# A change to a kernel

A Trainium2 kernel in Tile. Each change is traced through the code before it is run; then its result is given, and at the end why.

## The inputs

From the reference program:

~~~python
D_MODEL = 1024
BATCH = 1
SEQ = 1024
DEPTH = 1
DEC_BATCH = 1
DEC_SEQ = 32
PAST_LEN = 256
CHUNK = 64
N_BRANCH = 4
W_BR = D_MODEL
W_A = W_BR
W_B = W_BR
W_C = W_BR
H_D = 8
DK = D_MODEL // H_D
DV = W_BR // H_D
W_QK = H_D * DK
W_D = H_D * DV
K_A = 3
K_B = 4
H_B = 8
BW_B = W_B // H_B
K_C = 31
K_D = 4
LRU_C = 8.0
ALPHA = (2 * DEPTH) ** 0.25
BETA_INIT = (8 * DEPTH) ** -0.25
LN_EPS = 1e-5
RMS_EPS = 1e-6
L2_EPS = 1e-6
OFF_A = 0
OFF_B = OFF_A + 4 * W_A
OFF_C = OFF_B + 2 * W_B
OFF_D = OFF_C + 3 * W_C
OFF_DZ = OFF_D + 2 * W_QK + W_D
OFF_DA = OFF_DZ + W_D
OFF_DB = OFF_DA + H_D
OFF_G = OFF_DB + H_D
N_IN = OFF_G + N_BRANCH * D_MODEL
kernel_name = 'hybrid_streaming_encoder_step'
f32 = jnp.float32
_first_inputs = setup_inputs
_narrow_inputs = setup_inputs
~~~

The reference program's inputs, by name, type and shape:

~~~text
x_prompt: float32 [1, 1024, 1024]
x_sample: float32 [1, 32, 1024]
state_conv_a: float32 [1, 1, 2, 1024]
state_conv_b: float32 [1, 1, 3, 1024]
state_lru: float32 [1, 1, 1024]
state_conv_c: float32 [1, 1, 30, 1024]
state_conv_d: float32 [1, 1, 3, 3072]
state_delta: float32 [1, 1, 8, 128, 128]
ln_in_g: float32 [1024]
ln_in_b: float32 [1024]
w_in: float32 [1, 1024, 17424]
b_gate: float32 [1, 4, 1024]
a_conv_w: float32 [1, 3, 1024]
b_conv_w: float32 [1, 4, 1024]
b_conv_b: float32 [1, 1024]
b_wx: float32 [1, 8, 128, 128]
b_bx: float32 [1, 8, 128]
b_wa: float32 [1, 8, 128, 128]
b_ba: float32 [1, 8, 128]
b_lambda: float32 [1, 1024]
c_conv_w: float32 [1, 31, 1024]
c_conv_b: float32 [1, 1024]
c_ln_g: float32 [1, 1024]
c_ln_b: float32 [1, 1024]
d_conv_w: float32 [1, 4, 3072]
d_a_log: float32 [1, 8]
d_dt_bias: float32 [1, 8]
d_norm_g: float32 [1, 128]
w_branch: float32 [1, 4, 1024, 1024]
w_out: float32 [1, 1024, 1024]
ln_g: float32 [1, 1024]
ln_b: float32 [1, 1024]
~~~

## The kernel

This version passes the check below.

~~~python
from contextlib import ExitStack
import numpy as np
import concourse.bass as bass
import concourse.tile as tile
from concourse import mybir
from concourse._compat import with_exitstack
F32 = mybir.dt.float32
F32R = mybir.dt.float32r
AF = mybir.ActivationFunctionType
OP = mybir.AluOpType
PSUM = bass.MemoryType.PSUM
DRAM = bass.MemoryType.DRAM
D = 1024
KT = 8
TP = 1024
TS = 32
T = TP + TS
NCH = 3
CW = 352
H = 8
ALPHA = 2.0 ** 0.25
LN_EPS = 1e-5
RMS_EPS = 1e-6
L2_EPS = 1e-6
OFF_A = 0
OFF_B = 4 * D
OFF_C = 6 * D
OFF_D = 9 * D
OFF_DZ = 12 * D
OFF_DA = 13 * D
OFF_G = OFF_DA + 16
M_A, M_B, M_C, M_D, M_DZ, M_G, M_AB = 0, 32, 48, 72, 96, 104, 136
NM = 137
_COLS = [("ln_in_g", 8, 1), ("ln_in_b", 8, 1), ("a_w", 8, 3), ("b_w", 8, 4), ("b_b", 8, 1), ("bx", 8, 1),
         ("ba", 8, 1), ("lam", 8, 1), ("c_w", 8, 31), ("c_b", 8, 1), ("c_g", 8, 1), ("c_bb", 8, 1),
         ("d_w", 24, 4), ("d_g", 1, 1), ("bg", 32, 1), ("lru", 8, 1), ("h_a", 8, 2), ("h_b", 8, 3), ("h_d", 24, 3)]
COL = {}
NCOL = 0
for _n, _t, _k in _COLS:
    COL[_n] = (NCOL, _k)
    NCOL += _t * _k
@with_exitstack
def encoder_step(ctx: ExitStack, tc: tile.TileContext, I, O):
    nc = tc.nc
    act, dve, pool, pe, sp = nc.scalar, nc.vector, nc.gpsimd, nc.tensor, nc.sync
    const = ctx.enter_context(tc.tile_pool(name="const", bufs=1))
    xpool = ctx.enter_context(tc.tile_pool(name="xp", bufs=1))
    wpool = ctx.enter_context(tc.tile_pool(name="wp", bufs=2))
    wk = ctx.enter_context(tc.tile_pool(name="wk", bufs=2))
    mmp = ctx.enter_context(tc.tile_pool(name="mm", bufs=6, space=PSUM))
    auxp = ctx.enter_context(tc.tile_pool(name="aux", bufs=2, space=PSUM))
    dram = ctx.enter_context(tc.tile_pool(name="scratch", bufs=1, space=DRAM))
    def aux(shape=(128, 4, 128)):
        return auxp.tile(list(shape), F32, name="aux")
    cols = const.tile([128, NCOL], F32)
    tri = const.tile([128, 3, 128], F32)
    ident, upper, ones = tri[:, 0, :], tri[:, 1, :], tri[:, 2, :]
    rows = const.tile([128, 2, 8], F32)
    def bcast(src, n, m):
        return bass.AP(tensor=src.tensor, offset=src.offset, ap=[[0, 128], [m, n], [1, m]])
    def col(name, t, i=0):
        c0, k = COL[name]
        j = c0 + t * k + i
        return cols[:, j:j + 1]
    def colr(name, t):
        c0, k = COL[name]
        return cols[:, c0 + t * k:c0 + (t + 1) * k]
    st_a = const.tile([128, 2, 8, 2], F32)
    st_b = const.tile([128, 2, 8, 3], F32)
    st_d = const.tile([128, 2, 24, 3], F32)
    st_l = const.tile([128, 2, 8], F32)
    xh = xpool.tile([128, KT, T], F32R)
    xl = xpool.tile([128, KT, T], F32R)
    d_x = dram.tile([9, 128, D], F32)
    d_gc = dram.tile([72, 128], F32)
    d_ab = dram.tile([3, 128, 1024], F32)
    d_xy = dram.tile([3, 2, 128, 1024], F32)
    d_g = {n: dram.tile([18, 128, 4, 128], F32, name=f"d_{n}") for n in ("k", "qd", "ke", "r", "a", "pt")}
    d_o = dram.tile([8, 128, T], F32)
    d_ct = dram.tile([9, 128, D], F32)
    d_cn = dram.tile([8, 128, T], F32)
    d_y = dram.tile([8, 128, T], F32)
    d_mix = dram.tile([8, 128, T], F32)
    def tok(t):
        return (128 if t < 8 else TS), slice(t * 128, t * 128 + (128 if t < 8 else TS))
    def ev():
        return wk.tile([128, T], F32, name="ev", bufs=6)
    def cs(c):
        return slice(c * CW, (c + 1) * CW)
    queues = {}
    class Queue:
        def __init__(self, rate):
            self.rate, self.acc, self.items = rate, 0.0, []
        def step(self):
            if not self.items:
                self.acc = 0.0
                return
            self.acc += self.rate
            while self.acc >= 1.0 and self.items:
                self.acc -= 1.0
                if next(self.items[0], self) is self:
                    self.items.pop(0)
        def drain(self):
            while self.items:
                for _ in self.items.pop(0):
                    pass
    def queue(name, rate):
        queues[name] = Queue(rate)
        return queues[name]
    def bg():
        for q in queues.values():
            q.step()
    def wsplit(src, p=None):
        p = p or wpool
        raw = wpool.tile([128, KT, 128], F32, name="wr")
        sp.dma_start(raw, src)
        hi = p.tile([128, KT, 128], F32R, name="wh", bufs=2 if p is wpool else 3)
        act.copy(hi, raw)
        lo = p.tile([128, KT, 128], F32R, name="wl", bufs=2 if p is wpool else 3)
        dve.tensor_sub(lo, raw, hi.bitcast(F32))
        return hi, lo
    def wsplit_ab(src, p=None):
        raw = wpool.tile([128, KT, 128], F32, name="wr")
        sp.dma_start(raw, src)
        hi = wpool.tile([128, KT, 128], F32R, name="wh")
        act.copy(hi, raw)
        dve.tensor_sub(hi[:, :, 16:32], raw[:, :, 0:16], hi[:, :, 0:16].bitcast(F32))
        return hi, None
    class Job:
        def __init__(self, src, evict, done=None, rhs=None, split=wsplit, before=None, kouter=False):
            self.src, self.evict, self.done, self.rhs, self.split = src, evict, done, rhs or XR, split
            self.before, self.kouter, self.w = before, kouter, None
        def load(self, p=None):
            if self.w is None:
                self.w = self.split(self.src, p)
        def products(self):
            hi, lo = self.w
            if lo is None:
                return ((hi, 0), (hi, 1))
            return ((hi, 0), (hi, 1), (lo, 0))
        def chunk(self, c):
            ps = mmp.tile([128, 512], F32, name="mm")
            todo = [(w, self.rhs[r], k) for w, r in self.products() for k in range(KT)]
            for n, (w, r, k) in enumerate(todo):
                pe.matmul(ps[:, :CW], lhsT=w[:, k, :], rhs=r(k)[:, cs(c)], start=(n == 0), stop=(n == len(todo) - 1))
            self.evict(c, ps[:, :CW])
        def all_chunks(self):
            pss = [mmp.tile([128, 512], F32, name="mm") for _ in range(NCH)]
            todo = [(w, self.rhs[r], k) for k in range(KT) for w, r in self.products()]
            for n, (w, r, k) in enumerate(todo):
                for c in range(NCH):
                    pe.matmul(pss[c][:, :CW], lhsT=w[:, k, :], rhs=r(k)[:, cs(c)], start=(n == 0), stop=(n == len(todo) - 1))
            for c in range(NCH):
                self.evict(c, pss[c][:, :CW])
    XR = (lambda k: xh[:, k, :], lambda k: xl[:, k, :])
    def run(jobs, after=None):
        for i, j in enumerate(jobs):
            j.load()
            nxt = jobs[i + 1] if i + 1 < len(jobs) else after
            if nxt is not None:
                nxt.load()
            if j.before:
                j.before()
            if j.kouter:
                j.all_chunks()
            else:
                for c in range(NCH):
                    j.chunk(c)
                    bg()
            if j.done:
                j.done()
    def layer_stats(small, xt, r):
        st = small.tile([128, 2, 6], F32, name="bnst")
        for i in range(2):
            dve.bn_stats(st[r, i], xt[r, i * 512:(i + 1) * 512])
        mv = small.tile([128, 2], F32, name="mv")
        dve.bn_aggr(mv[r], st[r])
        rs = small.tile([128, 1], F32, name="rs")
        dve.tensor_scalar(rs[r], mv[r, 1:2], LN_EPS, None, op0=OP.add)
        act.activation(rs[r], rs[r], AF.Sqrt)
        dve.reciprocal(rs[r], rs[r])
        return mv[r, 0:1], rs[r]
    def pieces(c):
        return ((0, CW, 0),) if c < 2 else ((0, 320, 0), (320, 32, 1))
    def pad_tile(K1, hist, p, name):
        t = p.tile([128, 1116 if K1 == 30 else 1062], F32, name=name, bufs=2)
        pool.memset(t[:, 0:K1], 0.0)
        if K1 == 30:
            sp.dma_start(t[:, K1 + 1024:2 * K1 + 1024], hist)
        else:
            pool.tensor_copy(t[:, K1 + 1024:2 * K1 + 1024], hist)
        return t
    def pad_at(t, K1, c, o, n, late):
        a = c * CW + o + K1 * (1 + late)
        return t[:, a:a + n]
    def new_state(dst, i, t, K1):
        pool.tensor_copy(dst[:, 0, i, :], t[:, 1024:1024 + K1])
        pool.tensor_copy(dst[:, 1, i, :], t[:, 1056 + K1:1056 + 2 * K1])
    def conv(pad, K, name, ci, out, bias, acc):
        K1 = K - 1
        W = 1056 + K1
        acc = acc[:, 0:W]
        act.activation(acc, pad[:, 0:W], AF.Identity, scale=col(name, ci, 0), bias=bias)
        yield
        for i in range(1, K1):
            dve.scalar_tensor_tensor(acc, pad[:, i:i + W], col(name, ci, i), acc, op0=OP.mult, op1=OP.add)
            yield
        for a, o, n in ((0, 0, 1024), (K1 + 1024, 1024, 32)):
            dve.scalar_tensor_tensor(out[:, o:o + n], pad[:, a + K1:a + K1 + n], col(name, ci, K1), acc[:, a:a + n], op0=OP.mult, op1=OP.add)
    def short_conv(pad, K, name, ci, out, bias=0.0, p=None, accn="acc"):
        acc = (p or p1).tile([128, 1062], F32, name=accn, bufs=2 if p else 1)
        for _ in conv(pad, K, name, ci, out, bias, acc):
            pass
    p1c = ctx.enter_context(ExitStack())
    p1 = p1c.enter_context(tc.tile_pool(name="p1", bufs=2))
    sm = p1c.enter_context(tc.tile_pool(name="sm", bufs=1))
    def softplus(out, x, shape):
        t, s, z = (sm.tile(shape, F32, name=n) for n in ("sp_t", "sp_s", "sp_z"))
        act.activation(t, x, AF.Abs)
        act.activation(t, t, AF.Exp, scale=-1.0)
        dve.tensor_scalar(s, t, 2.0, None, op0=OP.add)
        dve.reciprocal(s, s)
        dve.tensor_mul(s, s, t)
        dve.tensor_mul(z, s, s)
        dve.tensor_scalar(t, z, 1.0 / 17, 1.0 / 15, op0=OP.mult, op1=OP.add)
        for d in (13, 11, 9, 7, 5, 3, 1):
            dve.tensor_mul(t, t, z)
            dve.tensor_scalar(t, t, 1.0 / d, None, op0=OP.add)
        dve.scalar_tensor_tensor(s, s, 2.0, t, op0=OP.mult, op1=OP.mult)
        dve.scalar_tensor_tensor(out, x, 0.0, s, op0=OP.max, op1=OP.add)
    abT = {}
    def ab_job():
        def evict(c, ps):
            if c == 0:
                abT[0] = ev()
            act.copy(abT[0][:32, cs(c)], ps[0:32])
        return Job(I["w_in"][M_AB], evict, decays, split=wsplit_ab)
    ab = sm.tile([128, 9, 16], F32)
    beta, ga, gc, eks, egc, kss, qss, cb, c1, c2 = (
        sm.tile([128, 9, 8], F32, name=n) for n in ("beta", "ga", "gc", "eks", "egc", "kss", "qss", "cb", "c1", "c2"))
    gend = sm.tile([128, 9, 8], F32)
    nea = sm.tile([128, 8], F32)
    def decays():
        pool.memset(ab, 0.0)
        pool.memset(gc, 0.0)
        pool.memset(kss, 1.0)
        pool.memset(qss, 1.0)
        ps = aux([128, 9, 32])
        for t in range(9):
            L, ts = tok(t)
            pe.transpose(ps[:L, t, :], abT[0][:32, ts], ident[:32, :32])
        for r, t in ((slice(0, 128), slice(0, 8)), (slice(0, TS), slice(8, 9))):
            act.copy(ab[r, t], ps[r, t, 0:16])
            dve.tensor_add(ab[r, t], ab[r, t], ps[r, t, 16:32])
        act.activation(beta, ab[:, :, 8:16], AF.Sigmoid)
        act.activation(nea, rows[:, 0], AF.Exp)
        dve.tensor_scalar(nea, nea, -1.0, None, op0=OP.mult)
        dve.tensor_add(ga, ab[:, :, 0:8], rows[:, None, 1, :].to_broadcast([128, 9, 8]))
        softplus(ga, ga, [128, 9, 8])
        dve.tensor_mul(ga, ga, nea[:, None, :].to_broadcast([128, 9, 8]))
        gp_, gs_ = ga[:, 0:8], ga[:TS, 8]
        ps = aux([128, 2, 9, 8])
        pe.matmul(ps[:, 0, 0:8], lhsT=upper, rhs=gp_, start=True, stop=True)
        pe.matmul(ps[:TS, 0, 8], lhsT=upper[:TS, :TS], rhs=gs_, start=True, stop=True)
        pe.matmul(ps[:, 1, 0:8], lhsT=ones, rhs=gp_, start=True, stop=True)
        pe.matmul(ps[:, 1, 8], lhsT=ones[:TS, :], rhs=gs_, start=True, stop=True)
        act.copy(gc[:, 0:8], ps[:, 0, 0:8])
        act.copy(gc[:TS, 8], ps[:TS, 0, 8])
        act.copy(gend, ps[:, 1])
        dve.tensor_sub(eks, gend, gc)
        act.activation(eks, eks, AF.Exp)
        act.activation(egc, gc, AF.Exp)
        act.activation(gend, gend, AF.Exp)
        gcT, gsT = ev()[:64, 0:128], ev()[:8, 0:TS]
        ps = aux([128, 2, 128])
        pe.matmul(ps[:64, 0, :], lhsT=gp_, rhs=upper, start=True, stop=True)
        pe.matmul(ps[:8, 1, :TS], lhsT=gs_, rhs=upper[:TS, :TS], start=True, stop=True)
        act.copy(gcT, ps[:64, 0, :])
        act.copy(gsT, ps[:8, 1, :TS])
        sp.dma_start(d_gc[0:64], gcT)
        sp.dma_start(d_gc[64:72, 0:TS], gsT)
    qkv_t = {}
    def qkv_job(j, h, early=False):
        i = j * 8 + h
        s = {}
        def evict(c, ps):
            if c == 0:
                s["p"] = pad_tile(3, colr("h_d", i), wk if early else p1, "padc" if early else "pad")
            for o, n, late in pieces(c):
                act.copy(pad_at(s["p"], 3, c, o, n, late), ps[:, o:o + n])
        def done():
            new_state(st_d, i, s["p"], 3)
            o = ev()
            short_conv(s["p"], 4, "d_w", i, o)
            act.activation(o, o, AF.Silu)
            qkv_t[j, h] = o
            if j == 2:
                qa.items.append(gdn_a(h))
                if h % 4 == 3:
                    qa.items.append(base(h // 4, 128))
                if h == 7:
                    qa.items.append(base(2, 8))
        return Job(I["w_in"][M_D + i], evict, done)
    def bc(a, n=128):
        return a[:, :, None].to_broadcast([a.shape[0], a.shape[1], n])
    def gt(name, bufs=1):
        return gp.tile([128, 4, 128], F32, name=name, bufs=bufs)
    def gdn_a(h):
        hg, h4 = divmod(h, 4)
        kT, qT, vT = (qkv_t.pop((j, h)) for j in (1, 0, 2))
        groups = [(0, 4, 128), (4, 4, 128), (8, 1, TS)]
        def put(name, t, c0, n, L, p=128):
            dst = d_g[name][hg * 9 + c0:hg * 9 + c0 + n, :p, h4, :L]
            sp.dma_start(dst.rearrange("c p n -> p c n"), t)
        def tv(t, c0, n, L):
            return t[:, c0 * 128:c0 * 128 + n * L].rearrange("p (c n) -> p c n", c=n)
        for c0, n, L in groups:
            put("k", tv(kT, c0, n, L), c0, n, L)
            cr = slice(c0, c0 + n)
            junk = gp.tile([128, 128], mybir.dt.bfloat16, name="junk")
            for src, dst in ((kT, kss), (qT, qss)):
                ps = aux()
                for c in range(n):
                    pe.transpose(ps[:L, c, :], tv(src, c0, n, L)[:, c, :], ident)
                for c in range(n):
                    act.activation(junk[:L], ps[:L, c, :], AF.Square, accum_out=dst[:L, c0 + c, h:h + 1])
                if src is kT:
                    ke = gt("st", 2)
                    dve.tensor_mul(ke[:L, :n], ps[:L, :n], bc(eks[:L, cr, h]))
                    put("ke", ke[:L, :n], c0, n, 128, L)
                yield
        r2 = gp.tile([128, 9], F32, name="r2")
        dve.tensor_scalar(r2, kss[:, :, h], L2_EPS, None, op0=OP.add)
        dve.reciprocal(r2, r2)
        dve.tensor_mul(cb[:, :, h], r2, beta[:, :, h])
        dve.scalar_tensor_tensor(c2[:, :, h], cb[:, :, h], -1.0, egc[:, :, h], op0=OP.mult, op1=OP.mult)
        act.activation(r2, r2, AF.Sqrt)
        dve.tensor_mul(c1[:, :, h], r2, beta[:, :, h])
        for c0, n, L in groups:
            cr = slice(c0, c0 + n)
            Gb = gt("Gb")
            src = d_gc[c0 * 8 + h:c0 * 8 + h + 1, 0:L]
            sp.dma_start(Gb[:, :n, :L], bass.AP(tensor=src.tensor, offset=src.offset, ap=[[0, 128], [8 * 128, n], [1, L]]))
            E = gt("E", 1)
            for c in range(n):
                dve.tensor_scalar(E[:L, c, :L], Gb[:L, c, :L], gc[:L, c0 + c, h:h + 1], None, op0=OP.subtract)
            act.activation(E[:L, :n, :L], E[:L, :n, :L], AF.Abs)
            act.activation(E[:L, :n, :L], E[:L, :n, :L], AF.Exp, scale=-1.0)
            EU = gt("EU")
            pool.affine_select(EU[:L, :n, :L], E[:L, :n, :L], pattern=[[0, n], [1, L]], compare_op=OP.is_ge, fill=0.0, base=0, channel_multiplier=-1)
            act.activation(Gb[:, :n, :L], Gb[:, :n, :L], AF.Exp)
            dve.tensor_mul(Gb[:, :n, :L], Gb[:, :n, :L], tv(qT, c0, n, L))
            put("qd", Gb[:, :n, :L], c0, n, L)
            ps = aux()
            for c in range(n):
                pe.transpose(ps[:L, c, :], tv(vT, c0, n, L)[:, c, :], ident)
            R = gt("st", 2)
            dve.tensor_mul(R[:L, :n], ps[:L, :n], bc(c1[:L, cr, h]))
            put("r", R[:L, :n], c0, n, 128, L)
            yield
            ps = aux()
            for c in range(n):
                kc = tv(kT, c0, n, L)[:, c, :]
                pe.matmul(ps[:L, c, :L], lhsT=kc, rhs=kc, start=True, stop=True)
            A = gt("st", 2)
            for c in range(n):
                dve.scalar_tensor_tensor(A[:L, c, :L], ps[:L, c, :L], cb[:L, c0 + c, h:h + 1], E[:L, c, :L], op0=OP.mult, op1=OP.mult)
            if L == 128:
                put("a", A, c0, n, L)
                dst = d_ab[hg].rearrange("(h c k) (i j) -> h k i c j", h=4, c=8, k=4, i=32)
                for k in range(4):
                    r = slice(32 * k, 32 * k + 32)
                    sp.dma_start(dst[h4, k, :, cr], A[r, :, r])
            else:
                sp.dma_start(d_ab[2, h].rearrange("(i j) -> i j", i=32), A[:L, 0, :L])
            yield
            ps = aux()
            for c in range(n):
                pe.matmul(ps[:L, c, :L], lhsT=tv(kT, c0, n, L)[:, c, :], rhs=tv(qT, c0, n, L)[:, c, :], start=True, stop=True)
            PT = gt("st", 2)
            dve.tensor_mul(PT[:L, :n, :L], ps[:L, :n, :L], EU[:L, :n, :L])
            put("pt", PT[:L, :n, :L], c0, n, L, L)
            yield
    ready = set()
    def base(g, P):
        a = gp.tile([128, 32, 32], F32, name="ba")[:P]
        x = gp.tile([128, 32, 32], F32, name="bx")[:P]
        tmp = gp.tile([128, 256], F32, name="bt")[:P]
        sp.dma_start(a, d_ab[g, :P].rearrange("p (i j) -> p i j", i=32))
        xf = x.rearrange("p i j -> p (i j)")
        pool.memset(xf, 0.0)
        pool.memset(xf[:, 0:1024:33], 1.0)
        for j in range(31):
            n, m = 31 - j, j + 1
            tv = tmp[:, :n * m].rearrange("p (i j) -> p i j", i=n)
            dve.tensor_tensor(tv, a[:, j + 1:, j:j + 1].to_broadcast([P, n, m]), x[:, j:j + 1, 0:m].to_broadcast([P, n, m]), op=OP.mult)
            dve.tensor_tensor(x[:, j + 1:, 0:m], x[:, j + 1:, 0:m], tv, op=OP.subtract)
            if j % 4 == 3:
                yield
        sp.dma_start(d_xy[g, 0, :P].rearrange("p (i j) -> p i j", i=32), x)
        dve.tensor_copy(a, x.rearrange("p i j -> p j i"))
        sp.dma_start(d_xy[g, 1, :P].rearrange("p (i j) -> p i j", i=32), a)
        if g < 2:
            qi.items.append(inverses(g))
            qs.items.append(states(g, range(8)))
        if g == 2:
            qi.items.append(inverses_s())
            qs.items.append(states(0, [8]))
            qs.items.append(states(1, [8]))
    XY = []
    nxy = [0]
    inv_t = {}
    halves = [(slice(lo, lo + 32), slice(lo + 32, lo + 64)) for lo in (0, 64)]
    def next_xy():
        nxy[0] += 1
        return XY[nxy[0] % 2]
    def load_g(name, hg, c, bufs, p=128, L=128):
        t = gt("l_" + name, bufs)
        sp.dma_start(t[:p, :, :L], d_g[name][hg * 9 + c, :p, :, :L])
        return t
    def inverses(hg):
        for c in range(8):
            while len(inv_t) >= 2:
                yield
            X, Y = next_xy()
            for i, t in ((0, X), (1, Y)):
                src = d_xy[hg, i].rearrange("(h c k) (i j) -> c k i h j", h=4, c=8, k=4, i=32)
                for k in range(4):
                    r = slice(32 * k, 32 * k + 32)
                    sp.dma_start(t[r, :, r], src[c, k])
            A = load_g("a", hg, c, 1)
            yield
            ps = aux()
            for ra, rb in halves:
                for h in range(4):
                    pe.matmul(ps[ra, h, 0:32], lhsT=A[rb, h, ra], rhs=Y[rb, h, rb], start=True, stop=True)
            Q = gp.tile([128, 4, 64], F32, name="Q")
            for ra, rb in halves:
                act.copy(Q[ra, :, 0:32], ps[ra, :, 0:32])
            yield
            ps = aux()
            ps2 = aux()
            for ra, rb in halves:
                for h in range(4):
                    pe.matmul(ps[rb, h, 0:32], lhsT=Q[ra, h, 0:32], rhs=X[ra, h, ra], start=True, stop=True)
                    pe.matmul(ps2[ra, h, 0:32], lhsT=X[ra, h, ra], rhs=Q[ra, h, 0:32], start=True, stop=True)
            for ra, rb in halves:
                dve.tensor_scalar(X[rb, :, ra], ps[rb, :, 0:32], -1.0, None, op0=OP.mult)
                act.mul(Y[ra, :, rb], ps2[ra, :, 0:32], -1.0)
            yield
            ps = aux()
            for h in range(4):
                pe.matmul(ps[:64, h, :64], lhsT=A[64:128, h, 0:64], rhs=Y[64:128, h, 64:128], start=True, stop=True)
            Q = gp.tile([128, 4, 64], F32, name="Q")
            act.copy(Q[:64], ps[:64, :, :64])
            yield
            ps = aux()
            for h in range(4):
                pe.matmul(ps[:64, h, :64], lhsT=X[0:64, h, 0:64], rhs=Q[0:64, h, :], start=True, stop=True)
            act.mul(Y[0:64, :, 64:128], ps[:64, :, :64], -1.0)
            inv_t[hg, c] = Y
            yield
    def inverses_s():
        for hg in range(2):
            while len(inv_t) >= 2:
                yield
            _, Y = next_xy()
            src = d_xy[2, 1].rearrange("(x h) (i j) -> x i h j", x=16, h=4 if False else 8, i=32)[0]
            sp.dma_start(Y[:TS, :, :TS], src[:, hg * 4:hg * 4 + 4])
            inv_t[hg, 8] = Y
            yield
    def states(hg, chunks):
        S = None
        for c in chunks:
            L, ts = tok(c)
            kT = load_g("k", hg, c, 1, 128, L)
            qd = load_g("qd", hg, c, 1, 128, L)
            ke = load_g("ke", hg, c, 1, L, 128)
            R = load_g("r", hg, c, 1, L, 128)
            PT = load_g("pt", hg, c, 1, L, L)
            hs = slice(hg * 4, hg * 4 + 4)
            if c == 8:
                S = gt("S", 2)
                sp.dma_start(S, I["delta"][hs].rearrange("h p n -> p h n"))
                yield
            if S is not None:
                ps = aux()
                for h in range(4):
                    pe.matmul(ps[:L, h, :], lhsT=kT[:, h, :L], rhs=S[:, h, :], start=True, stop=True)
                for h in range(4):
                    dve.scalar_tensor_tensor(R[:L, h], ps[:L, h], c2[:L, c, hg * 4 + h:hg * 4 + h + 1], R[:L, h], op0=OP.mult, op1=OP.add)
                yield
            while (hg, c) not in inv_t:
                yield
            Y = inv_t[hg, c]
            ps = aux()
            for h in range(4):
                pe.matmul(ps[:L, h, :], lhsT=Y[:L, h, :L], rhs=R[:L, h, :], start=True, stop=True)
            U = gt("U")
            act.copy(U[:L], ps[:L])
            del inv_t[hg, c]
            yield
            ps = aux()
            for h in range(4):
                pe.matmul(ps[:, h, :], lhsT=ke[:L, h, :], rhs=U[:L, h, :], start=True, stop=True)
            S2 = gt("S", 2)
            if S is not None:
                for h in range(4):
                    dve.scalar_tensor_tensor(S2[:, h], S[:, h], gend[:, c, hg * 4 + h:hg * 4 + h + 1], ps[:, h], op0=OP.mult, op1=OP.add)
            else:
                act.copy(S2, ps)
            if c >= 7:
                sp.dma_start(O["p_delta" if c == 7 else "s_delta"][hs].rearrange("h p n -> p h n"), S2)
            ps = aux()
            for h in range(4):
                if S is not None:
                    pe.matmul(ps[:L, h, :], lhsT=qd[:, h, :L], rhs=S[:, h, :], start=True, stop=False)
                pe.matmul(ps[:L, h, :], lhsT=PT[:L, h, :L], rhs=U[:L, h, :], start=S is None, stop=True)
            S = S2
            o = gt("o")
            f = gp.tile([128, 3, 4], F32, name="f")
            act.copy(o[:L], ps[:L])
            junk = gp.tile([128, 128], mybir.dt.bfloat16, name="junk")
            for h in range(4):
                act.activation(junk[:L], o[:L, h, :], AF.Square, accum_out=f[:L, 0, h:h + 1])
            dve.tensor_scalar(f[:L, 1], qss[:L, c, hs], L2_EPS, 128.0, op0=OP.add, op1=OP.mult)
            dve.reciprocal(f[:L, 1], f[:L, 1])
            dve.scalar_tensor_tensor(f[:L, 2], f[:L, 0], 1.0 / 128, f[:L, 1], op0=OP.mult, op1=OP.mult)
            dve.tensor_scalar(f[:L, 2], f[:L, 2], RMS_EPS, None, op0=OP.add)
            dve.reciprocal(f[:L, 2], f[:L, 2])
            dve.tensor_mul(f[:L, 2], f[:L, 2], f[:L, 1])
            act.activation(f[:L, 2], f[:L, 2], AF.Sqrt)
            dve.tensor_mul(o[:L], o[:L], bc(f[:L, 2]))
            yield
            ps = aux()
            for h in range(4):
                pe.transpose(ps[:, h, :L], o[:L, h, :], ident[:L, :L])
            oT = gt("oT")
            act.activation(oT[:, :, :L], ps[:, :, :L], AF.Copy, scale=col("d_g", 0))
            sp.dma_start(d_o[hs, :, ts].rearrange("h p n -> p h n"), oT[:, :, :L])
    cglu = {}
    def c_jobs(i):
        s = {}
        def sig(c, ps):
            if c == 0:
                s["s"] = ev()
            act.activation(s["s"][:, cs(c)], ps, AF.Sigmoid)
        def glu(c, ps):
            if c == 0:
                s["p"] = pad_tile(30, I["hist_c"][i], wk, "padc")
            for o, n, late in pieces(c):
                dve.tensor_mul(pad_at(s["p"], 30, c, o, n, late), ps[:, o:o + n], s["s"][:, c * CW + o:c * CW + o + n])
        def done():
            p = s["p"]
            sp.dma_start(O["p_conv_c"][i], p[:, 1024:1054])
            sp.dma_start(O["s_conv_c"][i], p[:, 1086:1116])
            qc.items.append(c_conv(i, p))
        return [Job(I["w_in"][M_C + 8 + i], sig), Job(I["w_in"][M_C + i], glu, done)]
    def c_conv(i, pad):
        acc = wk.tile([128, 1086], F32, name="accc", bufs=2)
        cv = acc[:, 0:T]
        out = ev()
        yield from conv(pad, 31, "c_w", i, out, col("c_b", i), acc)
        for t0, n in ((0, 4), (4, 4), (8, 1)):
            yield
            L = tok(t0)[0]
            ps = aux()
            for j in range(n):
                pe.transpose(ps[:L, j, :], out[:, tok(t0 + j)[1]], ident)
            ct = ev()[:, 0:512].rearrange("p (a b) -> p a b", a=4)
            act.copy(ct[:L, :n], ps[:L, :n])
            sp.dma_start(d_ct[t0:t0 + n, :L, i * 128:(i + 1) * 128].rearrange("t p n -> p t n"), ct[:L, :n])
    def norm_c(t):
        L, ts = tok(t)
        x = ev()
        sp.dma_start(x[:L, :D], d_ct[t, :L])
        yield
        mu, rs = layer_stats(wk, x, slice(0, L))
        dve.tensor_scalar(x[:L, :D], x[:L, :D], mu, rs, op0=OP.subtract, op1=OP.mult)
        for hf in range(2):
            yield
            ps = aux()
            for k in range(4):
                kk = hf * 4 + k
                pe.transpose(ps[:, k, :L], x[:L, kk * 128:(kk + 1) * 128], ident[:L, :L])
            ct = ev()[:, 0:512].rearrange("p (a b) -> p a b", a=4)
            for k in range(4):
                kk = hf * 4 + k
                act.activation(ct[:, k, :L], ps[:, k, :L], AF.Silu, scale=col("c_g", kk), bias=col("c_bb", kk))
            sp.dma_start(d_cn[hf * 4:hf * 4 + 4, :, ts].rearrange("k p n -> p k n"), ct[:, :, :L])
    def a_jobs(i):
        s = {}
        def xa(c, ps):
            if c == 0:
                s["x"] = ev()
            act.copy(s["x"][:, cs(c)], ps)
        def cx(c, ps):
            if c == 0:
                s["p"] = pad_tile(2, colr("h_a", i), p1, "pad")
            for o, n, late in pieces(c):
                dve.tensor_mul(pad_at(s["p"], 2, c, o, n, late), ps[:, o:o + n], s["x"][:, c * CW + o:c * CW + o + n])
        def cx_done():
            new_state(st_a, i, s["p"], 2)
            s["y"] = ev()
            short_conv(s["p"], 3, "a_w", i, s["y"])
        def zz(c, ps):
            if c == 0:
                s["z"] = ev()
            act.activation(s["z"][:, cs(c)], ps, AF.Silu)
        def zz_done():
            dve.tensor_mul(s["y"], s["y"], s["z"])
        def xs(c, ps):
            dve.tensor_mul(s["y"][:, cs(c)], ps, s["y"][:, cs(c)])
        def xs_done():
            sp.dma_start(d_y[i], s["y"])
        return [Job(I["w_in"][M_A + 16 + i], xa), Job(I["w_in"][M_A + 8 + i], cx, cx_done),
                Job(I["w_in"][M_A + 24 + i], zz, zz_done), Job(I["w_in"][M_A + i], xs, xs_done)]
    qi = queue("inv", 1)
    qs = queue("state", 1)
    qa = queue("gdn_a", 2)
    qc = queue("conv", 1.7)
    sp.dma_start(tri, I["tri"])
    sp.dma_start(cols, I["cols"])
    sp.dma_start(rows, bcast(I["rows"], 2, 8))
    first = [ab_job()] + [qkv_job(1, 0), qkv_job(0, 0), qkv_job(2, 0, True), qkv_job(1, 1, True)]
    with tc.tile_pool(name="p0", bufs=2) as p0:
        for t in range(9):
            L, ts = tok(t)
            xt = p0.tile([128, D], F32, name="xt", bufs=3)
            sp.dma_start(xt[:L], I["x_prompt"][ts, :] if t < 8 else I["x_sample"])
            if t < 2:
                first[t].load()
            mu, rs = layer_stats(p0, xt, slice(0, L))
            dve.tensor_scalar(xt[:L], xt[:L], mu, rs, op0=OP.subtract, op1=OP.mult)
            sp.dma_start(d_x[t, :L], xt[:L])
            for hf in range(2):
                ps = aux()
                for k in range(4):
                    kk = hf * 4 + k
                    pe.transpose(ps[:, k, :L], xt[:L, kk * 128:(kk + 1) * 128], ident[:L, :L])
                z = p0.tile([128, 4, 128], F32, name="z")
                for k in range(4):
                    kk = hf * 4 + k
                    if k == 3:
                        act.activation(z[:, k, :L], ps[:, k, :L], AF.Identity, scale=col("ln_in_g", kk), bias=col("ln_in_b", kk))
                    else:
                        dve.tensor_scalar(z[:, k, :L], ps[:, k, :L], col("ln_in_g", kk), col("ln_in_b", kk), op0=OP.mult, op1=OP.add)
                ks = slice(hf * 4, hf * 4 + 4)
                act.copy(xh[:, ks, ts], z[:, :, :L])
                pool.tensor_tensor(xl[:, ks, ts], z[:, :, :L], xh[:, ks, ts].bitcast(F32), op=OP.subtract)
            if t in (2, 5, 8):
                for j in first:
                    j.load(p0)
                    j.chunk((t - 2) // 3)
        for j in first:
            j.done()
    gp = p1c.enter_context(tc.tile_pool(name="gp", bufs=1))
    for b in range(2):
        XY.append([gp.tile([128, 4, 128], F32, name=f"xy{b}{i}") for i in range(2)])
        for t in XY[b]:
            pool.memset(t, 0.0)
    jobs = []
    for h in range(1, 8):
        jobs += [qkv_job(j, h) for j in (1, 0, 2) if (j, h) != (1, 1)]
    for i in range(8):
        jobs += c_jobs(i) + a_jobs(i)
    def gated(m, i, src):
        s = {}
        def before():
            s["x"] = ev()
            sp.dma_start(s["x"], src[i])
        def evict(c, ps):
            if c == 0:
                s["z"] = ev()
            act.activation(s["z"][:, cs(c)], ps, AF.Silu)
        def done():
            dve.tensor_mul(s["z"], s["z"], s["x"])
            put_y(i, s["z"])
        return Job(I["w_in"][m + i], evict, done, before=before)
    Y_H, Y_L = [None] * 8, [None] * 8
    def put_y(i, y):
        Y_H[i] = yp.tile([128, T], F32R, name=f"yh{i}")
        Y_L[i] = yp.tile([128, T], F32R, name=f"yl{i}")
        act.copy(Y_H[i], y)
        dve.tensor_sub(Y_L[i], y, Y_H[i].bitcast(F32))
    YR = (lambda k: Y_H[k], lambda k: Y_L[k])
    zd = [gated(M_DZ, i, d_o) for i in range(8)]
    zc = [gated(M_C + 16, i, d_cn) for i in range(8)]
    run(jobs, zd[0])
    for q in (qa, qi, qs):
        while q.items:
            bg()
    qc.rate = 2.0
    nsp = const.tile([128, 2, 8], F32)
    nlam = sm.tile([128, 8], F32)
    c0 = COL["lam"][0]
    dve.tensor_scalar(nlam, cols[:, c0:c0 + 8], -1.0, None, op0=OP.mult)
    softplus(nsp[:, 0], nlam, [128, 8])
    dve.tensor_scalar(nsp[:, 1], nsp[:, 0], -8.0, None, op0=OP.mult)
    dve.tensor_scalar(nsp[:, 0], nsp[:, 0], -4.0, None, op0=OP.mult)
    p1c.close()
    def b_jobs(i):
        s = {}
        def xb(c, ps):
            if c == 0:
                s["p"] = pad_tile(3, colr("h_b", i), wk, "padc")
            for o, n, late in pieces(c):
                act.copy(pad_at(s["p"], 3, c, o, n, late), ps[:, o:o + n])
        def xb_done():
            new_state(st_b, i, s["p"], 3)
            xc = s["xc"] = ev()
            short_conv(s["p"], 4, "b_w", i, xc, col("b_b", i), wk, "accc")
            s["h"], s["l"] = (wk.tile([128, T], F32R, name="ev", bufs=6) for _ in range(2))
            act.copy(s["h"], xc)
            dve.tensor_sub(s["l"], xc, s["h"].bitcast(F32))
            wr = wpool.tile([128, 2, 128], F32, name="gwr", bufs=1)
            wh = wpool.tile([128, 2, 128], F32R, name="gwh", bufs=1)
            wl = wpool.tile([128, 2, 128], F32R, name="gwl", bufs=1)
            sp.dma_start(wr[:, 0], I["b_wx"][i])
            sp.dma_start(wr[:, 1], I["b_wa"][i])
            act.copy(wh, wr)
            dve.tensor_sub(wl, wr, wh.bitcast(F32))
            s["w"] = wh, wl
        def zz(c, ps):
            if c == 0:
                s["z"] = ev()
            act.activation(s["z"][:, cs(c)], ps, AF.Silu)
        def gates():
            wh, wl = s["w"]
            g = s["g"] = wk.tile([128, T], F32, name="padc", bufs=2)
            gx = s["gx"] = wk.tile([128, T], F32, name="accc", bufs=2)
            for c in range(NCH):
                for t, j, b in ((g, 1, "ba"), (gx, 0, "bx")):
                    ps = mmp.tile([128, 512], F32, name="mm")
                    for n, (w, r) in enumerate(((wh, "h"), (wh, "l"), (wl, "h"))):
                        pe.matmul(ps[:, :CW], lhsT=w[:, j, :], rhs=s[r][:, cs(c)], start=(n == 0), stop=(n == 2))
                    act.activation(t[:, cs(c)], ps[:, :CW], AF.Sigmoid, bias=col(b, i))
                if c < 2:
                    yield
            xc = s["xc"]
            dve.tensor_mul(xc, xc, gx)
            e = gx
            act.activation(e, g, AF.Exp, scale=nsp[:, 1, i:i + 1])
            act.activation(g, g, AF.Tanh, scale=nsp[:, 0, i:i + 1])
            dve.scalar_tensor_tensor(g, e, 1.0, g, op0=OP.add, op1=OP.mult)
            a = e
            dve.tensor_scalar(a, g, 1.0, None, op0=OP.add)
            dve.scalar_tensor_tensor(g, a, 1.0, g, op0=OP.add, op1=OP.mult)
            act.activation(g, g, AF.Sqrt, scale=-1.0)
            dve.tensor_mul(xc, xc, g)
            h = g
            dve.tensor_tensor_scan(h[:, 0:TP], a[:, 0:TP], xc[:, 0:TP], 0.0, op0=OP.mult, op1=OP.add)
            dve.tensor_tensor_scan(h[:, TP:T], a[:, TP:T], xc[:, TP:T], col("lru", i), op0=OP.mult, op1=OP.add)
            pool.tensor_copy(st_l[:, 0, i:i + 1], h[:, TP - 1:TP])
            pool.tensor_copy(st_l[:, 1, i:i + 1], h[:, T - 1:T])
            dve.tensor_mul(h, h, s["z"])
            put_y(i, h)
        return [Job(I["w_in"][M_B + i], xb, xb_done), Job(I["w_in"][M_B + 8 + i], zz, lambda: qb.items.append(gates()))]
    yp = ctx.enter_context(tc.tile_pool(name="yp", bufs=1))
    G = {}
    def gate_job(n, d, last):
        def evict(c, ps):
            if c == 0:
                G[d] = ev() if not last or d < 6 else wk.tile([128, T], F32, name="padc", bufs=2)
            act.activation(G[d][:, cs(c)], ps, AF.Sigmoid, bias=col("bg", n * 8 + d))
        return Job(I["w_in"][M_G + n * 8 + d], evict)
    def wb_job(n, d, prev, last):
        s = {}
        def before():
            if prev:
                s["m"] = wk.tile([128, T], F32, name="accc", bufs=2)
                sp.dma_start(s["m"], d_mix[d])
        def evict(c, ps):
            dve.tensor_mul(G[d][:, cs(c)], ps, G[d][:, cs(c)])
            if prev:
                dve.tensor_add(G[d][:, cs(c)], G[d][:, cs(c)], s["m"][:, cs(c)])
        def done():
            if not last:
                sp.dma_start(d_mix[d], G[d])
        return Job(I["w_branch"][n * 8 + d], evict, done, rhs=YR, before=before, kouter=last and d == 7)
    def branch_jobs(n, prev, last=False):
        g = [gate_job(n, d, last) for d in range(8)]
        w = [wb_job(n, d, prev, last) for d in range(8)]
        if last:
            return g, w
        r = g[0:2]
        for d in range(8):
            r += [w[d]] + g[d + 2:d + 3]
        return r
    qb = queue("b", 1)
    qn = queue("norm", 1)
    jd = branch_jobs(3, False)
    jc = branch_jobs(2, True)
    jb = [j for i in range(8) for j in b_jobs(i)]
    jbb = branch_jobs(1, True)
    ga_, wa_ = branch_jobs(0, True, last=True)
    run(zd, jd[0])
    run(jd[:2], jd[2])
    qc.drain()
    qn.items += [norm_c(t) for t in range(9)]
    run(jd[2:], zc[0])
    qn.drain()
    run(zc, jc[0])
    run(jc, jb[0])
    run(jb, jbb[0])
    run(jbb[:1], jbb[1])
    qb.drain()
    run(jbb[1:], ga_[0])
    for k in range(8):
        y = wk.tile([128, T], F32, name="accc", bufs=2)
        sp.dma_start(y, d_y[k])
        put_y(k, y)
    run(ga_, wa_[0])
    woh = xpool.tile([128, KT, T], F32R, name="xh")
    wol = xpool.tile([128, KT, T], F32R, name="xl")
    def w_out():
        for k in range(KT):
            w = wk.tile([128, T], F32, name="accc", bufs=2)
            sp.dma_start(w[:, :D], I["w_out"][k * 128:(k + 1) * 128, :])
            act.copy(woh[:, k, :D], w[:, :D])
            dve.tensor_sub(wol[:, k, :D], w[:, :D], woh[:, k, :D].bitcast(F32))
            yield
    qn.items.append(w_out())
    run(wa_[:7], wa_[7])
    qn.drain()
    run(wa_[7:])
    for k in range(8):
        put_y(k, G[k])
    for nm, t in (("conv_a", st_a), ("conv_b", st_b), ("conv_d", st_d)):
        for s, p in ((0, "p_"), (1, "s_")):
            sp.dma_start(O[p + nm], t[:, s].rearrange("p a b -> p (a b)"))
    sp.dma_start(O["lru"], st_l)
    def wide(src):
        t = wpool.tile([128, D], F32, name="wr")
        sp.dma_start(t, bass.AP(tensor=src.tensor, offset=src.offset, ap=[[0, 128], [1, D]]))
        return t
    gi, bi = (wpool.tile([128, D], F32, name="wh") for _ in range(2))
    go, bo = (wpool.tile([128, D], F32, name="wl") for _ in range(2))
    for t, n, i in ((gi, "ln_in", 0), (bi, "ln_in", 1), (go, "ln_out", 0), (bo, "ln_out", 1)):
        src = I[n][i:i + 1]
        sp.dma_start(t, bass.AP(tensor=src.tensor, offset=src.offset, ap=[[0, 128], [1, D]]))
    for t in (8, 0, 1, 2, 3, 4, 5, 6, 7):
        r = slice(0, 128) if t < 8 else slice(96, 128)
        ts = slice(t * 128, t * 128 + 128) if t < 8 else slice(928, 1056)
        xr = wk.tile([128, T], F32, name="accc", bufs=2)[r, :D]
        sp.dma_start(xr, d_x[t, :r.stop - r.start])
        pool.tensor_tensor(xr, xr, gi[r], op=OP.mult)
        pool.tensor_tensor(xr, xr, bi[r], op=OP.add)
        y = ev()
        for c in range(2):
            ps = mmp.tile([128, 512], F32, name="mm")
            hs = slice(c * 512, (c + 1) * 512)
            todo = [(a, w, k) for k in range(KT) for a, w in ((Y_H, woh), (Y_L, woh), (Y_H, wol))]
            for n, (a, w, k) in enumerate(todo):
                pe.matmul(ps, lhsT=a[k][:, ts], rhs=w[:, k, hs], start=(n == 0), stop=(n == len(todo) - 1))
            dve.scalar_tensor_tensor(y[r, hs], xr[:, hs], ALPHA, ps[r], op0=OP.mult, op1=OP.add)
        mu, rs = layer_stats(wk, y, r)
        yy = y[r, :D]
        dve.tensor_scalar(yy, yy, mu, rs, op0=OP.subtract, op1=OP.mult)
        dve.tensor_mul(yy, yy, go[r])
        dve.tensor_add(yy, yy, bo[r])
        sp.dma_start(O["y_prompt"][ts, :] if t < 8 else O["y_sample"], yy)
def _tiles(w):
    n = w.shape[1] // 128
    return np.ascontiguousarray(w.reshape(KT, 128, n, 128).transpose(2, 1, 0, 3))
def _cols(w):
    k, n = w.shape
    return w.reshape(k, n // 128, 128).transpose(2, 1, 0).reshape(128, -1)
def kernel(**inputs):
    import concourse.bacc as _bacc
    from concourse.bass_utils import run_bass_kernel_spmd as _run
    a = {k: np.asarray(v) for k, v in inputs.items()}
    f = np.float32
    w = a["w_in"][0]
    w_in = np.concatenate([
        _tiles(w[:, :OFF_DA]), _tiles(w[:, OFF_G:]),
        _tiles(np.concatenate([w[:, OFF_DA:OFF_G], np.zeros((D, 112), f)], axis=1))])
    src = {
        "ln_in_g": a["ln_in_g"][None], "ln_in_b": a["ln_in_b"][None], "a_w": a["a_conv_w"][0], "b_w": a["b_conv_w"][0],
        "b_b": a["b_conv_b"], "bx": a["b_bx"].reshape(1, D), "ba": a["b_ba"].reshape(1, D), "lam": a["b_lambda"],
        "c_w": a["c_conv_w"][0], "c_b": a["c_conv_b"], "c_g": a["c_ln_g"], "c_bb": a["c_ln_b"], "d_w": a["d_conv_w"][0],
        "d_g": a["d_norm_g"], "bg": a["b_gate"].reshape(1, 4 * D), "lru": a["state_lru"].reshape(1, D),
        "h_a": a["state_conv_a"][0, 0], "h_b": a["state_conv_b"][0, 0], "h_d": a["state_conv_d"][0, 0],
    }
    arrays = {
        "x_prompt": a["x_prompt"][0], "x_sample": a["x_sample"][0],
        "cols": np.concatenate([_cols(src[n]) for n, _, _ in _COLS], axis=1),
        "tri": np.stack([np.eye(128, dtype=f), np.triu(np.ones((128, 128), f)), np.ones((128, 128), f)], axis=1),
        "rows": np.stack([a["d_a_log"][0], a["d_dt_bias"][0]]),
        "ln_in": np.stack([a["ln_in_g"], a["ln_in_b"]]),
        "ln_out": np.stack([a["ln_g"][0], a["ln_b"][0]]),
        "w_in": w_in,
        "w_branch": np.concatenate([_tiles(a["w_branch"][0, n]) for n in range(4)]),
        "hist_c": a["state_conv_c"][0, 0].reshape(30, 8, 128).transpose(1, 2, 0),
        "w_out": a["w_out"][0], "b_wx": a["b_wx"][0], "b_wa": a["b_wa"][0], "delta": a["state_delta"][0, 0],
    }
    arrays = {k: np.ascontiguousarray(v) for k, v in arrays.items()}
    outs = {"y_prompt": (TP, D), "y_sample": (TS, D), "lru": (128, 2, 8), "p_delta": (H, 128, 128), "s_delta": (H, 128, 128)}
    for p in "ps":
        outs.update({f"{p}_conv_a": (128, 16), f"{p}_conv_b": (128, 24), f"{p}_conv_c": (8, 128, 30), f"{p}_conv_d": (128, 72)})
    nc = _bacc.Bacc("TRN2", target_bir_lowering=False, num_devices=1)
    I = {k: nc.dram_tensor(f"in_{k}", v.shape, F32, kind="ExternalInput").ap() for k, v in arrays.items()}
    O = {k: nc.dram_tensor(f"out_{k}", s, F32, kind="ExternalOutput").ap() for k, s in outs.items()}
    with tile.TileContext(nc) as tc:
        encoder_step(tc, I, O)
    r = _run(nc, [{f"in_{k}": v for k, v in arrays.items()}], core_ids=[0]).results[0]
    g = {k: r[f"out_{k}"] for k in outs}
    def state(x, n, k):
        return np.ascontiguousarray(x.reshape(128, n, k).transpose(2, 1, 0).reshape(1, 1, k, n * 128))
    res = [g["y_prompt"][None], g["y_sample"][None]]
    for s, p in ((0, "p"), (1, "s")):
        res += [state(g[f"{p}_conv_a"], 8, 2), state(g[f"{p}_conv_b"], 8, 3),
                np.ascontiguousarray(g["lru"][:, s].T.reshape(1, 1, D)),
                np.ascontiguousarray(g[f"{p}_conv_c"].transpose(2, 0, 1).reshape(1, 1, 30, D)), state(g[f"{p}_conv_d"], 24, 3), g[f"{p}_delta"][None, None]]
    return tuple(res)
~~~

## The check

Each version is built for the chip and then run in the instruction-level simulator with its race detector on. The run must end, and the outputs must be finite and agree with the reference within bounds. A version can fail by a data race, a semaphore race, a deadlock, NaN or inf, wrong values, a read of memory that it has not written, or a refusal by the build. The simulator fills memory that was never written with NaN and refuses most reads of bytes that still belong to an earlier tile. Tile gives a tile its slot at its first write; tiles of one tag take their slots in the order in which the code first writes them, while other ready work may be reordered; a deadlock over slots is found when the kernel is built.

## Change 1, to the kernel above

~~~diff
--- before.py
+++ after.py
@@ -179,6 +179,11 @@
         dve.tensor_scalar(rs[r], mv[r, 1:2], LN_EPS, None, op0=OP.add)
         act.activation(rs[r], rs[r], AF.Sqrt)
         dve.reciprocal(rs[r], rs[r])
+        v = small.tile([128, 2], F32, name="nw")
+        dve.tensor_scalar(v[r, 0:1], mv[r, 1:2], LN_EPS, None, op0=OP.add)
+        dve.scalar_tensor_tensor(v[r, 1:2], v[r, 0:1], rs[r], rs[r], op0=OP.mult, op1=OP.mult)
+        dve.tensor_scalar(v[r, 1:2], v[r, 1:2], -0.5, 1.5, op0=OP.mult, op1=OP.add)
+        dve.tensor_mul(rs[r], rs[r], v[r, 1:2])
         return mv[r, 0:1], rs[r]
     def pieces(c):
         return ((0, CW, 0),) if c < 2 else ((0, 320, 0), (320, 32, 1))
@@ -618,21 +623,21 @@
     qi = queue("inv", 1)
     qs = queue("state", 1)
     qa = queue("gdn_a", 2)
-    qc = queue("conv", 1.7)
-    sp.dma_start(tri, I["tri"])
-    sp.dma_start(cols, I["cols"])
-    sp.dma_start(rows, bcast(I["rows"], 2, 8))
-    first = [ab_job()] + [qkv_job(1, 0), qkv_job(0, 0), qkv_job(2, 0, True), qkv_job(1, 1, True)]
+    qc = queue("conv", 1.3)
+    ZD = 0
+    first = [ab_job(), qkv_job(1, 0), qkv_job(0, 0), qkv_job(2, 0, True), qkv_job(1, 1, True)]
     with tc.tile_pool(name="p0", bufs=2) as p0:
-        for t in range(9):
+        X0 = {}
+        def load_x(t):
+            X0[t] = p0.tile([128, D], F32, name="xt", bufs=4)
+            sp.dma_start(X0[t][:tok(t)[0]], I["x_prompt"][tok(t)[1], :] if t < 8 else I["x_sample"])
+        def norm_x(t):
             L, ts = tok(t)
-            xt = p0.tile([128, D], F32, name="xt", bufs=3)
-            sp.dma_start(xt[:L], I["x_prompt"][ts, :] if t < 8 else I["x_sample"])
-            if t < 2:
-                first[t].load()
+            if t + 2 < 9:
+                load_x(t + 2)
+            xt = X0[t]
             mu, rs = layer_stats(p0, xt, slice(0, L))
             dve.tensor_scalar(xt[:L], xt[:L], mu, rs, op0=OP.subtract, op1=OP.mult)
-            sp.dma_start(d_x[t, :L], xt[:L])
             for hf in range(2):
                 ps = aux()
                 for k in range(4):
@@ -641,17 +646,27 @@
                 z = p0.tile([128, 4, 128], F32, name="z")
                 for k in range(4):
                     kk = hf * 4 + k
-                    if k == 3:
+                    if k > ZD:
                         act.activation(z[:, k, :L], ps[:, k, :L], AF.Identity, scale=col("ln_in_g", kk), bias=col("ln_in_b", kk))
                     else:
                         dve.tensor_scalar(z[:, k, :L], ps[:, k, :L], col("ln_in_g", kk), col("ln_in_b", kk), op0=OP.mult, op1=OP.add)
                 ks = slice(hf * 4, hf * 4 + 4)
                 act.copy(xh[:, ks, ts], z[:, :, :L])
                 pool.tensor_tensor(xl[:, ks, ts], z[:, :, :L], xh[:, ks, ts].bitcast(F32), op=OP.subtract)
-            if t in (2, 5, 8):
-                for j in first:
-                    j.load(p0)
-                    j.chunk((t - 2) // 3)
+            sp.dma_start(d_x[t, :L], xt[:L])
+        load_x(0)
+        load_x(1)
+        sp.dma_start(tri, I["tri"])
+        sp.dma_start(cols, I["cols"])
+        sp.dma_start(rows, bcast(I["rows"], 2, 8))
+        for c in range(NCH):
+            for t in range(3 * c, 3 * c + 3):
+                norm_x(t)
+            if c == 0:
+                for n, j in enumerate(first):
+                    j.load(None if n < 2 else p0)
+            for j in first:
+                j.chunk(c)
         for j in first:
             j.done()
     gp = p1c.enter_context(tc.tile_pool(name="gp", bufs=1))
@@ -690,7 +705,6 @@
     for q in (qa, qi, qs):
         while q.items:
             bg()
-    qc.rate = 2.0
     nsp = const.tile([128, 2, 8], F32)
     nlam = sm.tile([128, 8], F32)
     c0 = COL["lam"][0]
@@ -788,17 +802,17 @@
             r += [w[d]] + g[d + 2:d + 3]
         return r
     qb = queue("b", 1)
-    qn = queue("norm", 1)
+    qn = queue("norm", 1.2)
     jd = branch_jobs(3, False)
     jc = branch_jobs(2, True)
     jb = [j for i in range(8) for j in b_jobs(i)]
     jbb = branch_jobs(1, True)
     ga_, wa_ = branch_jobs(0, True, last=True)
     run(zd, jd[0])
-    run(jd[:2], jd[2])
+    run(jd[:8], jd[8])
     qc.drain()
     qn.items += [norm_c(t) for t in range(9)]
-    run(jd[2:], zc[0])
+    run(jd[8:], zc[0])
     qn.drain()
     run(zc, jc[0])
     run(jc, jb[0])
@@ -856,9 +870,8 @@
             dve.scalar_tensor_tensor(y[r, hs], xr[:, hs], ALPHA, ps[r], op0=OP.mult, op1=OP.add)
         mu, rs = layer_stats(wk, y, r)
         yy = y[r, :D]
-        dve.tensor_scalar(yy, yy, mu, rs, op0=OP.subtract, op1=OP.mult)
-        dve.tensor_mul(yy, yy, go[r])
-        dve.tensor_add(yy, yy, bo[r])
+        dve.scalar_tensor_tensor(yy, yy, mu, go[r], op0=OP.subtract, op1=OP.mult)
+        dve.scalar_tensor_tensor(yy, yy, rs, bo[r], op0=OP.mult, op1=OP.add)
         sp.dma_start(O["y_prompt"][ts, :] if t < 8 else O["y_sample"], yy)
 def _tiles(w):
     n = w.shape[1] // 128
~~~

### Trace

1. Hunks in order.
- H1 `layer_stats`: new tile `nw` [128,2] in `small` (p0 or wk), four DVE ops that rescale `rs`.
- H2: `qc` rate 1.7→1.3. Const loads move after `load_x(0)`, `load_x(1)`. `xt` goes from bufs 3 to 4, prefetched two ahead.
- H3: `k > ZD` moves more `aux` PSUM reads to ACT. The `d_x` store moves to the end of `norm_x`. All five `first` weight loads are issued at c==0 (tags `wr`, `wh`, `wl`).
- H4: `qc.rate = 2.0` removed.
- H5: `qn` rate 1.2. The `jd` split moves from 2 to 8, which touches `ev` (6 slots), `padc`, `accc`, `d_ct`.
- H6: the final norm becomes two `scalar_tensor_tensor`.

2. H1. `v0 = var+eps`, `v1 = (v0*rs)*rs`, `v1 = -0.5*v1+1.5`, `rs *= v1` is one Newton step for the inverse square root. `v[r,0:1]` is written before it is read, and `v[r,1:2]` is written by the second op. All operands use partitions `r`. For r = 96:128, both tensor inputs and the pointer scalar start at 96. The Trainium skill, page VectorE: DVE Perf Modes, says the build refuses differing start partitions, and it warns of a hang for inputs in different quadrants; neither condition arises here. The same-engine read-after-write on `rs` gets Tile's semaphores.

3. H6. `((yy-mu)*go)*rs + bo` equals the old formula. `yy`, `go[r]`, `bo[r]`, `mu` and `rs` all start at `r.start`, so both instructions are legal.

4. `xt` slots. Tile t+2 is written at the start of `norm_x(t)` and takes slot (t+2) mod 4.
- t=2 loads tile 4 into tile 0's slot; tile 0's last reader is the `d_x[0]` store in `norm_x(0)`, earlier in the code.
- t=6 loads tile 8 over tile 4.
- t=7 and t=8 load nothing.
- `tri` and `cols` are written before `norm_x(0)` reads `ident` and `col`.
- The `d_x` store still carries the normalised `xt`.

5. Weights. n=0 takes wpool `wh` (ab, no `lo`). n=1 takes the second `wh` and one `wl`. n=2..4 take p0 `wh`/`wl`, bufs 3. This is the same assignment as before. The five `wr` tiles rotate through 2 slots, each released by its own copy and subtract. Chunk c reads columns up to 352(c+1): 352≤384, 704≤768, 1056≤1056, all written by the `norm_x` calls above it. p0 grows 4 KiB per partition and closes before `gp` opens. `gp` holds 16 two-KiB `gt` slots, 8 KiB of XY and 9 KiB of `ba`/`bx`/`bt`, about 50 KiB. p0 holds 16+4+24 = 44 KiB, so the peak does not move. wk gains two padded `nw` slots.

6. PSUM reads of `ps`. k=0 goes to DVE and k=1..3 to ACT, in one bank. Tile serialises same-bank accesses of two engines within a tensor, so no collision arises.

7. `qc` backlog. One `c_conv` costs 1+29+3 yields plus the end = 34 steps. Each group i has 6 jobs, 18 `bg` calls. Conv 0 is appended after job 2 of group 0. At 1.3, 18 calls give 23.4 steps, so at the start of group i, 15.6+23.4(i−1) steps are done.

8. Can `padc` (2 slots) deadlock? Pad i is first written by `pool.memset` at glu chunk 0 of group i, 3 calls in: 19.5+23.4(i−1) steps. It needs pad i−2 released. That pad's last read follows 30 yields, at step 34(i−2)+31.
- i=2: 42.9 vs 31, fine.
- i=3: 66.3 vs 65, so step 65 has been issued; fine by one step.
- i=4: 89.7 vs 99, not yet issued.
- At 1.7, i=7: 25.5+183.6 = 209 vs 201, so the passing code always met this bound.

From i=4 on, pad 4's first write precedes in code the last reads of pad 2.

9. Is that a cycle? Tile orders by dependency and may move ready work ahead. The remaining conv 2 ops need pad 2, `accc` and `out`. `acc` and `out` are created at conv 2's first step (69), and `acc` is written there. `out = ev()` is first written only at step 99, by the final taps. Tiles of one tag are first written in code order, so `out`(2) must follow every `ev` tile first written before it in code.

10. Position of step 99. Calls counted from the conv 0 append: 99/1.3 = 76.2, so call 77. Group 4 starts after 12+54 = 66 calls.
- sig(4): calls 67–69.
- glu(4): 70–72.
- xa(4): 73–75.
- cx(4): 76–78.

Step 99 falls after cx chunk 1. The `ev` tiles first written before it are `s["s"]`(4) and `s["x"]`(4), and neither write depends on pad 4. `s["s"]`(4) stays live while glu waits. `x`(4) needs three `mm` tiles after glu's three blocked ones, and 6 banks suffice, since sig's are freed. `wh` for xa needs sig's slot, which is free. `out`(2) then needs a slot with `s`, `x` held, which fits in 6. So i=4 can resolve.

11. i=5. Pad 5 needs pad 3 released, at step 133; 133/1.3 = 102.3, call 103. Group 5 starts after call 84.
- sig 85–87, glu 88–90, xa 91–93, cx 94–96, zz 97–99, xs 100–102.
- Call 103 follows sig(6) chunk 0.

So `out`(3) must be first written after `s`(5), `x`(5), `y`(5), `z`(5) and `s`(6), plus conv 2's `ct` tiles.

12. Following the `mm` chain. glu(5)'s three PSUM tiles stay held until pad 5 exists, leaving 3 banks. Those could carry xa, cx, zz, xs and sig(6) in turn. glu's weights are released once its matmuls finish, so `wh` also rotates. For `ev`, the live set is:
- `s`(5), held until glu.
- `y`(5), freed after its store.
- `s`(6) and `out`(3).

This appears to fit, so i=5 is not certainly a cycle.

13. i=6. Pad 4 is released at step 167, call 129 (128.5). Group 6 starts after 102 and group 7 after 120: sig(7) is 121–123, glu(7) 124–126, xa(7) 127–129. `out`(4) is first written after xa chunk 2, so it follows `x`(7) in `ev` order. `x`(7) is written from an `mm` tile that follows glu(7)'s three tiles in tag order.
- glu(6)'s three `mm` tiles wait for pad 6, which waits for pad 4.
- glu(7)'s three wait for pad 7, which follows pad 6.
- All 6 `mm` slots are then held, so xa(7) gets none.
- `x`(7) is never written, so `out`(4) is never written.
- Pad 4 is never released.

The cycle closes. Extra `bg` calls come only after `run(jobs, zd[0])`, so these counts hold. A float error of one call leaves step 167 after xa(7) chunk 0.

14. Remaining places. `qc.drain()` still precedes `norm_c`, so `d_ct` is complete. `qn` at 1.2 over 8 jobs (28.8 of 36 steps) is finished by `qn.drain()` before `zc` reads `d_cn`.

15. Weighing. The arithmetic, operand and prefetch changes close. The slot cycle through `padc`, `ev` and `mm` in step 13 holds on every schedule, and an earlier stall at step 10 or 12 would be of the same kind. Slot deadlocks are found at build, before any value is computed. The forecast is a deadlock caused by the 1.3 rate.

Verdict before the run: it deadlocks (chance of passing: 9 in 100).

### Result

The version deadlocked.

~~~text
DeadlockException: Deadlock detected!
Tile gwr_16648 (needed by I-16651, InstDMACopy from kernel.py::733) is waiting for a slot of tag 'gwr' (without tag= or offset=, a tile's tag is its name) of pool 'wp' (bufs=1); all of that tag's slots are held by gwr_16406.
Tile gwh_16407 (needed by I-16411, InstTensorCopy from kernel.py::735) is waiting for a slot of tag 'gwh' (without tag= or offset=, a tile's tag is its name) of pool 'wp' (bufs=1); all of that tag's slots are held by gwh_16165.
Tile padc_10285 (needed by I-10286, InstMemset from kernel.py::192) is waiting for a slot of tag 'padc' (without tag= or offset=, a tile's tag is its name) of pool 'wk' (bufs=2); all of that tag's slots are held by padc_9144, padc_9716.
Tile wh_10992 (needed by I-10993, InstTensorCopy from kernel.py::118) is waiting for a slot of tag 'wh' (without tag= or offset=, a tile's tag is its name) of pool 'wp' (bufs=2); all of that tag's slots are held by wh_10808, wh_10902.
Tile mm_10906 (needed by I-10907, InstMatmult from kernel.py::145) is waiting for a slot of tag 'mm' (without tag= or offset=, a tile's tag is its name) of pool 'mm' (bufs=6); all of that tag's slots are held by mm_10260, mm_10292, mm_10320, mm_10812, mm_10843, mm_10870.
Tile wr_11200 (needed by I-11201, InstDMACopy from kernel.py::116) is waiting for a slot of tag 'wr' (without tag= or offset=, a tile's tag is its name) of pool 'wp' (bufs=2); all of that tag's slots are held by wr_10990, wr_11110.
If the tiles on a line above must be live at the same time, raise bufs= for their tag or give some of them another tag.
  line 917, in kernel: with tile.TileContext(nc) as tc:
~~~

## Trying a fix

Step 13 found this cycle. `padc_10285` waits on `padc_9144` and `padc_9716`; the two glu triples hold all six `mm` slots, so `mm_10906`, the next `xa` tile, gets none. The rate 1.3 set it off; 1.7 meets step 8's bound, 209.1 against 201, and cures the backlog itself.

~~~diff
--- before.py
+++ after.py
@@ -624,5 +624,5 @@
     qs = queue("state", 1)
     qa = queue("gdn_a", 2)
-    qc = queue("conv", 1.3)
+    qc = queue("conv", 1.7)
     ZD = 0
     first = [ab_job(), qkv_job(1, 0), qkv_job(0, 0), qkv_job(2, 0, True), qkv_job(1, 1, True)]
~~~

At 1.7, pad i-2 has its last read issued before pad i is first written, for every i up to 7. About 37 conv steps remain after the last group; the 24 calls of `run(zd, jd[0])` cover 40.8 even without `qc.rate = 2.0`, and `qc.drain()` still stands. No space is added. The remaining risk is a fault in the new norm code or in the `jd` split that the deadlock hid; both trace clean. Chance of passing: 92 in 100.

The patched version passed the check.

The pass confirms that 1.7 ends the deadlock in the check; the patched version was not run on a chip. It cures the cycle and gives up the change's lower `qc` rate. "Cures the backlog itself" is too strong: 18 calls give 30.6 steps against 34, so the backlog still grows, and pad 7 has about 8 steps to spare. No run tested the Newton step, the final norm or the `jd` split alone.

## Why change 1 failed

The check's rule decides the case: tiles of one tag are first written in code order, so `out`(4) must follow `x`(7) in `ev`, and `x`(7) needs an `mm` slot behind both blocked `glu` triples. The taps that first write `out`(4) are the last reads of pad 4, whose slot pad 6 waits for. Before the change, the rate 1.7 alone protected these lines: each last pad read was issued before the write that reuses its slot. Nothing in the code enforces that order.

On a chip. The build stops while the instructions are being ordered, so no program exists and nothing reaches a chip.

The trace in hindsight. Step 13 decided it, and it holds: step 167 falls on call 129 (167/1.3 = 128.5), after `xa`(7), and the message shows six held `mm` tiles in two triples. The counts of steps 7, 8, 10 and 11 recompute as written.

The doubt of steps 12 and 15 about an earlier stall is likely settled. The message shows two blocked triples, while i=4 and i=5 block one `glu` each, and no `ev` slot wait is listed.

Step 4's slot numbers assume rotation, and step 5's "peak does not move" is an estimate. The value checks of steps 2 and 3 were not reached on the failing version. The patched version keeps those lines and passed with them. The trace named no second fault, and the run showed none.

To carry over. When the step rate of a background generator is lowered, count for each trip whether the last read of a few-slot tile is still issued before the first write that reuses its slot. Where it is not, follow the same-tag write order to see whether that read comes to wait for work that the blocked write holds up, here through evictions that fill every `mm` slot.
